# A change to a kernel

A Trainium2 kernel in raw Bass. Each change is traced through the code before it is run; then its result is given, and at the end why.

## The inputs

From the reference program:

~~~python
D_MODEL = 1024
BATCH = 1
SEQ = 256
DEPTH = 1
CTX_LEN = 256
GRID_W = 64
GDN_HEADS = 8
GDN_DK = 64
GDN_DV = 64
SSD_HEADS = 8
SSD_HEADDIM = 64
SSD_GROUPS = 2
SSD_STATE = 128
CONV_W = 5
CHUNK = 64
N_EXPERTS = 32
TOP_K = 4
D_EXPERT = 1024
SWIGLU_LIMIT = 7.0
SWIGLU_ALPHA = 1.702
MOE_BLOCK = 256
EPS = 1e-6
GDN_QK = GDN_HEADS * GDN_DK
GDN_V = GDN_HEADS * GDN_DV
GDN_CONV_CH = 2 * GDN_QK + GDN_V
GDN_COLS = GDN_CONV_CH + GDN_V + 4 * GDN_HEADS
SSD_INNER = SSD_HEADS * SSD_HEADDIM
SSD_BC = SSD_GROUPS * SSD_STATE
SSD_CONV_CH = SSD_INNER + 2 * SSD_BC
SSD_COLS = SSD_CONV_CH + SSD_INNER + 2 * SSD_HEADS
IN_COLS = GDN_COLS + SSD_COLS
D_MIX = GDN_V + SSD_INNER
kernel_name = "hybrid_gdn_ssd_moe_diffusion_layer"
~~~

The reference program's inputs, by name, type and shape:

~~~text
x: float32 [1, 256, 1024]
c: float32 [1, 1024]
ctx: float32 [1, 256, 1024]
c_ctx: float32 [1024]
w_ada: float32 [1, 1024, 6144]
b_ada: float32 [1, 6144]
norm_pre_mix: float32 [1, 1024]
norm_post_mix: float32 [1, 1024]
norm_pre_ffn: float32 [1, 1024]
norm_post_ffn: float32 [1, 1024]
w_in: float32 [1, 1024, 3632]
gdn_conv_w: float32 [1, 5, 1536]
gdn_A_log: float32 [1, 2, 8]
gdn_dt_bias: float32 [1, 2, 8]
gdn_norm_w: float32 [1, 64]
ssd_conv_w: float32 [1, 5, 1024]
ssd_conv_b: float32 [1, 1024]
ssd_A_log: float32 [1, 2, 8]
ssd_dt_bias: float32 [1, 2, 8]
ssd_D: float32 [1, 8]
ssd_norm_w: float32 [1, 512]
w_out: float32 [1, 1024, 1024]
w_router: float32 [1, 1024, 32]
b_router: float32 [1, 32]
w_gate: float32 [1, 32, 1024, 1024]
b_gate: float32 [1, 32, 1024]
w_up: float32 [1, 32, 1024, 1024]
b_up: float32 [1, 32, 1024]
w_down: float32 [1, 32, 1024, 1024]
b_down: float32 [1, 32, 1024]
~~~

## The kernel

This version passes the check below. Parts that the changes do not touch are left out, as marked.

~~~python
from contextlib import ExitStack
import concourse.bass as bass
from concourse import mybir
F32 = mybir.dt.float32
BF16 = mybir.dt.bfloat16
I32 = mybir.dt.int32
ALU = mybir.AluOpType
ACT = mybir.ActivationFunctionType
AX = mybir.AxisListType
P = 128
D = 1024
KT = D // P
CTX = SEQ = 256
ROWS, GRID_W = 4, 64
H = 8
C = 64
NT = 4
# ... lines 18 to 26 left out
LEVELS = (2, 4, 8, 16, 32)
# ... lines 28 to 34 left out
FM = ([("k", i, True) for i in range(4)] + [("q", i, False) for i in range(4)]
      + [("v", i, True) for i in range(4)] + [("xs", i, True) for i in range(4)]
      + [("b", i, True) for i in range(2)] + [("c", i, False) for i in range(2)])
NFM = len(FM)
NKQ = 8
TURNED = []
for _i in range(NKQ, NFM):
    if FM[_i][0] in ("v", "xs", "b"):
        TURNED.append(_i)
    if NKQ + 2 <= _i < NKQ + 6:
# ... lines 45 to 50 stand in the diff
    for name, n in (("ident", 128), ("pick", 2), ("eps", 1), ("lnq", 1), ("zero", 1),
                    ("tri", 256), ("neg", 256), ("same", 128), ("row", 256),
                    ("qmask", 5 * 256), ("rowb", 128),
                    ("before", 128), ("ones", 128), ("slots", 128), ("iota32", 32),
                    ("eye96", 32)):
        CONSTS[name] = (at, n)
# ... lines 57 to 59 left out
NFIRST = CONSTS["tri"][0]
# ... lines 61 to 72 left out
    def mark(self, *step):
        self.n += 1
        if step:
            key = (self.name,) + step
            assert self.book.new.get(key, (self.sem_name,))[0] == self.sem_name, step
            self.book.new[key] = (self.sem_name, self.n)
        return self.sem, 1
    def own(self):
        return self.sem, self.n if self.turn is None else self.turn * self.per + self.n
    def at(self, who, *step, back=0, turn=None):
        name, value = self.book.old.get((who,) + step) or self.book.new.get((who,) + step) or (f"{who}_dry", 1)
        assert self.book.dry or (who,) + step in self.book.old, (who, step)
        if name in self.book.per_old:
            value = ((self.turn if turn is None else turn) - back) * self.book.per_old[name] + value
        return self.sems(name), value
# ... lines 88 to 94 left out
def view(ap, *dims):
    names = "abcdef"[:len(dims)]
    if len(dims) == 1:
        return ap
    return ap.rearrange(f"p ({' '.join(names)}) -> p {' '.join(names)}",
                        **{n: d for n, d in zip(names[:-1], dims[:-1])})
def lay_out_sbuf():
    at = {}
    def put(base, *items):
        for name, n in items:
            assert name not in at
            at[name] = (base, n)
            base += n
        assert base <= ARENA, (base, items)
        return base
# ... lines 110 to 113 left out
    g = put(ops, ("ada", 2 * 4096), ("modp", 4 * 512), ("modq", 512), ("nrm", 6 * 512), ("wsm", 384))
    late = ops + 14336
    assert g <= late
    put(late, ("xmT", KT * 768), ("win", 3 * 1024), ("pad", 2 * 520), ("conv", 2 * 512), ("xh", D), ("sc", 256))
    g = put(ops, ("MT", 2 * 2048), ("attnT", 2048), ("DT", 4 * 512))
    assert g == at["modp"][0]
    g = put(g, ("X0", 1024), ("XT0", 1024), ("Q", 1024), ("XTf", 2048), ("Xn", 512), ("Tn", 512))
    assert g == late
    put(g, ("kdS", 4096), ("US", 4096), ("WT", 2048), ("keG", 4 * 512))
    free = CONSTS["qmask"][0]
# ... lines 124 to 130 stand in the diff
    at["ahead1"] = (at["h"][0], 4096)
    e = put(e, ("ahead0", 4096), ("ring", PIECES * 4096))
    assert at["ahead2"][0] + 4096 == at["h"][0] and at["ahead1"][0] + 4096 == at["route"][0]
    put(at["ring"][0] + 3 * 4096, ("wout", KT * D), ("yt", 4 * 512), ("mixT", KT * 256))
    assert at["wout"][0] >= at["O"][0] + 1024 and at["yt"][0] >= at["kdS"][0] + 8192
    e = put(CONSTS["tri"][0], ("bst", D), ("b_part01", D), ("wr", 256))
    assert e <= CONSTS["before"][0]
    put(CONSTS["tri"][0], ("hid", 4 * 512))
    put(CONSTS["tri"][0], ("passed", BLOCKS * 32))
    put(at["cols"][0], ("b_part2", 512))
    put(at["cols"][0], ("hid4", 512))
# ... lines 142 to 144 left out
AT = lay_out_sbuf()
def layer_program(nc, book, x, ctx, consts, cc, b_ada, w_ada, wfm, wz, wsm, cols, small, wrow, w_out, w_router,
                  w_gate, w_up, w_down, b_gate, b_up, b_down, out):
    stack = ExitStack()
    with stack:
        arena = stack.enter_context(nc.sbuf_tensor("arena", [P, ARENA], F32))
        intab = stack.enter_context(nc.sbuf_tensor("intab", [1, 112], I32))
        ps = [stack.enter_context(nc.psum_tensor(f"bank{i}", [P, 512], F32))[:, :] for i in range(8)]
# ... lines 153 to 157 left out
        def area(name, lo=0, n=None):
            base, size = AT[name]
            n = size - lo if n is None else n
            assert lo + n <= size, name
            return arena[:, base + lo:base + lo + n]
        def const(name, lo=0, n=None):
            base, size = CONSTS[name]
            return area("const", base + lo, size - lo if n is None else n)
        ident = const("ident")
# ... lines 167 to 169 left out
        eye64, eye32, group = area("eye64"), area("eye32"), area("group")
        qmask = view(const("qmask"), 5, 2, 128)
# ... lines 172 to 178 left out
        dskip, gnw = area("small", 64, 8), area("small", 72, 64)
# ... lines 180 to 186 left out
        zs = view(area("z"), 4, 512)
# ... lines 188 to 239 left out
        MT = view(area("MT"), 2, 32, C)
        X0, XT0, Q = (view(area(n), 2, 16, 32) for n in ("X0", "XT0", "Q"))
        XTf = view(area("XTf"), 32, C)
        Xn, Tn = (view(area(n), 16, 32) for n in ("Xn", "Tn"))
        keG = view(area("keG"), 4, H, C)
        WT = [view(area("WT", 1024 * t, 1024) if t < 2 else area("kT", 1024 * (t - 2), 1024), 4, 2, 128) for t in range(NT)]
        attnT = view(area("attnT"), 2, 2, H, C)
        Z8, Y8 = (view(area(n), 4, 8, 8) for n in ("Z8", "Y8"))
# ... lines 248 to 253 stand in the diff
        tric = view(area("tric"), 2, C)
        steps = ([view(area("attnT", 512 * G, 512), H, C) for G in range(4)] + [view(area("Q", 512 * G, 512), H, C) for G in range(2)]
# ... lines 256 to 262 stand in the diff
        SSt = view(area("Q"), 2, 512)
        mix = view(area("mix"), 2, D)
# ... lines 265 to 269 left out
        dskip_eye = area("XT0", 512, 512)
# ... lines 271 to 345 left out
        def _(sp):
# ... lines 347 to 390 left out
            for i in range(3, NFM):
                sp.wait_ge(*L.at("pe", "fm", i - 3))
# ... lines 393 to 396 left out
                    load_ada(use)
            L.stage("proj")
# ... lines 399 to 405 stand in the diff
            load("wout0", wout[:, 0:4], w_out_v[:, 0:4])
            for m, b in enumerate((b_gate, b_up, b_down)):
# ... lines 408 to 414 left out
            def piece(n, first, expert):
                m, c = order[n]
                place = (PIECES * first + n) % PLACES
                src = halves[m][bass.ds(expert, 1), c].rearrange("e p n -> p (e n)")
                sp.dma_start(places[place], src).then_inc(sems(f"in_place{place}"), 16)
# ... lines 420 to 472 left out
        def _(pe):
# ... lines 474 to 679 left out
            def unit(b, u):
# ... lines 681 to 752 stand in the diff
                            for par in range(2):
                                for half in range(2):
                                    r = slice(64 * half, 64 * half + 64)
                                    last = mm(ps[half][64 * par:64 * par + 64, 256 * d + 64 * hp:256 * d + 64 * hp + 64],
                                              keG[r, 2 * (t % 2) + d, 2 * hp + par, :], XTf[r, 16 * d + 8 * (t % 2) + 2 * hp + par, :],
# ... lines 758 to 765 stand in the diff
                                last = mm(ps[2 + d][r, 64 * head:64 * head + 64], XTf[r, 16 * d + 8 * (t % 2) + head, :],
                                          v_tm[r, t, 64 * head:64 * head + 64], start=True, stop=True)
# ... lines 768 to 777 stand in the diff
                    for half in range(2):
                        r = slice(64 * half, 64 * half + 64)
                        last = mm(bk[r, 64 * head:64 * head + 64], gA[r, 2 + t, ch:ch + 1].broadcast_to([64, 64]),
# ... lines 781 to 786 stand in the diff
                            r = slice(64 * half, 64 * half + 64)
                            tokens = slice(128 * t + 64 * half, 128 * t + 64 * half + 64)
                            last = mm(ps[7][r, 64 * (2 * t + g):64 * (2 * t + g) + 64],
                                      bT[:, g, 256 + 128 * t + 64 * half:320 + 128 * t + 64 * half], cT[:, g, tokens], start=True, stop=True)
                last.then_inc(*L.mark("cb"))
            def ssd_input(n, d):
                t, half = divmod(step_of(n, d), 2)
# ... lines 794 to 801 left out
            pe.wait_ge(*L.at("act", "pad", NFM - 1))
# ... lines 803 to 827 stand in the diff
            pe.wait_ge(*L.at("dve", "srel", 1))
            for n in range(8):
                if n:
                    pe.wait_ge(*L.at("dve", "S", n))
                    for head in range(H):
                        hp, par = divmod(head, 2)
                        r = slice(64 * par, 64 * par + 64)
                        for d in range(2):
                            t, half = divmod(step_of(n, d), 2)
# ... lines 837 to 1085 left out
        def _(act):
# ... lines 1087 to 1153 left out
            def silu_of(i):
# ... lines 1155 to 1157 left out
                dst = {"k": kT, "q": qT, "b": bT, "c": cT}[kind][:, j] if kind in "kqbc" else conv[:, i % 2, 0:w]
                f(dst, conv[:, i % 2, 0:w], ACT.Silu).then_inc(*L.mark("silu", i))
            def turned_of(i):
# ... lines 1161 to 1163 left out
                dst = {"k": k_tm, "v": v_tm, "xs": xs_tm, "b": b_tm}[kind][:, :, 128 * j:128 * j + 128]
                f(dst, view(ps[4 + n % 2][:, :], 4, 128), ACT.Copy).then_inc(*L.mark("turned", i))
            for i in range(NFM + 1):
# ... lines 1167 to 1175 left out
                if i == NKQ + 1:
                    for m in range(NKQ):
                        act.wait_ge(*L.at("pe", "ssq", m))
                        bk = ps[(2, 6, 4, 5)[m % 4]]
# ... lines 1180 to 1193 left out
                if ADA_AT <= i < ADA_AT + 8:
# ... lines 1195 to 1198 left out
                    f(modq, ps[3][:, :], ACT.Copy).then_inc(*L.mark("mod", use))
                if NKQ + 1 < i < NFM:
# ... lines 1201 to 1205 left out
            act.nop().then_inc(*L.mark("end", "proj"))
            barrier(act, L, "proj")
# ... lines 1208 to 1228 stand in the diff
                    for half in range(2):
                        f(WT[t][:, :, :, 64 * half:64 * half + 64].rearrange("p h d c -> p d h c"), view(ps[half][:, :], 2, 4, C),
                          ACT.Copy, scale=-1.0).then_inc(*L.mark("WT", t))
                    if b == 0:
                        for d in range(2):
                            act.wait_ge(*L.at("pe", "U", 2 * t + d))
                            for half in range(2):
                                r = slice(64 * half, 64 * half + 64)
                                f(US[r, step_of(2 * t + half, d)], ps[2 + d][r, :], ACT.Copy).then_inc(*L.mark("U", 2 * t + d))
            def ssd_decay(G):
                act.wait_ge(*L.at("dve", "srel", G))
                f(sM[:, G], sM[:, G], ACT.Exp).then_inc(*L.mark("sDT", G))
            def ssd_steps(G):
                t, d = divmod(G, 2)
                act.wait_ge(*L.at("dve", "smt", G))
                for head in range(H):
                    f(sM[:, G, head], sM[:, G, head], ACT.Copy,
                      scale=sp_[:, 2 + t, 16 + 8 * d + head:17 + 8 * d + head]).then_inc(*L.mark("sM", G))
            def ssd_weigh(t, d):
                act.wait_ge(*L.at("pool", "wss"))
                act.wait_ge(*L.at("pe", "W", 3))
                for head in range(H):
                    f(xw[1][:, t - 2, d, head, :], xs_tm[:, t, 64 * head:64 * head + 64], ACT.Copy,
                      scale=wss[:, t, 8 * d + head:8 * d + head + 1]).then_inc(*L.mark("xw", t, d))
# ... lines 1253 to 1261 stand in the diff
            ssd_weigh(2, 0)
            for d in range(2):
                act.wait_ge(*L.at("pe", "BX", 0, d))
                f(SSt[:, d], ps[2 + d][:, :], ACT.Copy).then_inc(*L.mark("SS", 1, d))
            ssd_decay(2)
            ssd_weigh(3, 1)
            ssd_decay(3)
# ... lines 1269 to 1274 left out
            for t in range(2):
                act.wait_ge(*L.at("dve", "Oss", t))
                f(ssq[:, 8 * t:8 * t + 8], ngrp[:, t, 0:8], ACT.Sqrt, scale=1.0 / C, bias=const("eps")).then_inc(*L.mark("Or", t))
            act.wait_ge(*L.own())
            L.stage("ssd")
            def mixed_out(m, t):
                act.wait_ge(*L.at("pe", "mixT", m, t))
                src = view(ps[1][:, :], 4, 128)
                if m == 0:
                    f(mixT[:, 0:4, 128 * t:128 * t + 128], src, ACT.Copy).then_inc(*L.mark("mixT", m, t))
                else:
                    for k in range(4):
                        dst = mixT[:, 4 + k, :].rearrange("p (r w) -> p w r", r=ROWS)[:, 32 * t:32 * t + 32, :]
# ... lines 1288 to 1383 left out
        def _(dve):
# ... lines 1385 to 1545 left out
                v.tensor_tensor(DTs[G], view(ps[g_bank[G]][:, :], H, C), DTs[G], ALU.add).then_inc(*L.mark("rel", G))
            def couple(G):
# ... lines 1548 to 1551 left out
                for par in range(2):
# ... lines 1553 to 1556 left out
                    src = bk[:, 256:512] if t == 1 else bk[:, 0:256]
                    v.tensor_tensor(MT[:, b, u + par:u + 8:2], view(src, 4, C), DT_, ALU.mult).then_inc(*L.mark("MT", G))
            def pack_blocks(b):
                dve.wait_ge(*L.own())
                packed = view(area("tmp", 512, 512), 32, 16)
                for g in range(4):
                    src, of = MT[:, b, :, 16 * g:16 * g + 16], group[:, g:g + 1]
# ... lines 1564 to 1567 left out
                        v.scalar_tensor_tensor(out=packed, in0=src, scalar=of, in1=packed, op0=ALU.mult, op1=ALU.add).then_inc(*L.mark("packed", b))
                dve.wait_ge(*L.own())
                v.transpose(view(area("tmp", 0, 512), 16, 32), packed.rearrange("p u c -> p c u")).then_inc(*L.mark())
            def solve_rows(b):
                dve.wait_ge(*L.own())
                both = view(area("tmp", 0, 512), 16, 2, 16).rearrange("p c j r -> p j c r")
                for j in range(2):
                    blk = both[:, j]
                    for q in range(2):
                        e_ = slice(8 * q, 8 * q + 8)
# ... lines 1578 to 1586 left out
                for i in range(2, 8):
# ... lines 1588 to 1592 left out
                    v.tensor_reduce(Y8[:, :, i, 0:i], t_, AX.X, ALU.add).then_inc(*L.mark())
            def solve_corner(b):
                t_ = view(area("tmp"), 2, 8, 8, 8)
                dve.wait_ge(*L.own())
                for j in range(2):
                    v.tensor_tensor(t_[:, j], Y8[:, 2 * j].rearrange("p j k -> p k j").unsqueeze(2).broadcast_to([P, 8, 8, 8]),
                                    Z21[:, j].unsqueeze(1).broadcast_to([P, 8, 8, 8]), ALU.mult).then_inc(*L.mark())
                dve.wait_ge(*L.own())
                v.tensor_reduce(T1.rearrange("p a b c -> p (a b c)"), view(area("tmp"), 128, 8), AX.X, ALU.add).then_inc(*L.mark())
                dve.wait_ge(*L.own())
                for j in range(2):
                    v.tensor_tensor(t_[:, j], Y8[:, 2 * j + 1].unsqueeze(2).broadcast_to([P, 8, 8, 8]),
                                    T1[:, j].unsqueeze(1).broadcast_to([P, 8, 8, 8]), ALU.mult).then_inc(*L.mark())
            def solve_whole(b):
                t_ = view(area("tmp"), 2, 8, 8, 8)
                dve.wait_ge(*L.own())
                for j in range(2):
                    for q in range(2):
                        e_ = slice(8 * q, 8 * q + 8)
                        v.tensor_tensor(Ysym[:, j, e_, e_], Y8[:, 2 * j + q], Y8[:, 2 * j + q].rearrange("p j k -> p k j"), ALU.add).then_inc(*L.mark())
                    v.tensor_reduce(Ysym[:, j, 8:16, 0:8], t_[:, j], AX.X, ALU.add).then_inc(*L.mark())
                dve.wait_ge(*L.own())
                for j in range(2):
                    v.tensor_copy(Ysym[:, j, 0:8, 8:16], Ysym[:, j, 8:16, 0:8].rearrange("p r k -> p k r")).then_inc(*L.mark("Ysym", b))
            def spread_inverses(b):
# ... lines 1618 to 1643 stand in the diff
                if ADA_AT < i <= ADA_AT + 8:
                    row_out(i - ADA_AT + 3)
                if i == 2:
                    dve.wait_ge(*L.at("pe", "cum"))
                    for d in range(2):
                        for t in range(NT):
# ... lines 1650 to 1655 left out
                    v.tensor_tensor(Gs, Gc[:, :, 0:16], lnb, ALU.add).then_inc(*L.mark("Gs"))
                if i == NKQ + 2:
# ... lines 1658 to 1664 stand in the diff
                if i == SOLVE_AT + 1:
                    decay(2)
# ... lines 1667 to 1684 left out
            def quarter(i):
# ... lines 1686 to 1692 stand in the diff
            solve_rows(1)
# ... lines 1694 to 1705 stand in the diff
                cb = view(ps[7][:, 128 * (G // 2):128 * (G // 2) + 128], 2, C).unsqueeze(2).broadcast_to([P, 2, 4, C])
                s_ = sM[:, G].rearrange("p (g h) c -> p g h c", g=2)
                v.tensor_tensor(s_, s_, cb, ALU.mult).then_inc(*L.mark("smt", G))
            def ssd_state(n, d):
                dve.wait_ge(*L.at("pe", "BX", n, d))
# ... lines 1711 to 1720 stand in the diff
                ssd_couple(G)
            for n in range(4):
                t, d = divmod(n, 2)
                dve.wait_ge(*L.at("pe", "U", 4 + n))
                for half in range(2):
                    r = slice(64 * half, 64 * half + 64)
                    v.tensor_copy(US[r, step_of(4 + 2 * t + half, d)], ps[2 + n % 2][r, :]).then_inc(*L.mark("U", 4 + n))
            for n in range(8):
                if n:
                    dve.wait_ge(*L.at("pe", "WS", n))
                    if n < 4:
                        dve.wait_ge(*L.at("act", "U", 3))
# ... lines 1733 to 1747 left out
                        v.tensor_copy(nxt[:, 256 * d:256 * d + 256], ps[4 + d][:, 0:256]).then_inc(*L.mark("S", 1))
# ... lines 1749 to 1752 left out
                        v.tensor_tensor(nxt[:, c_], Se[:, n % 2, c_], ps[4 + d][:, 0:256], ALU.add).then_inc(*L.mark("S", n + 1))
# ... lines 1754 to 1762 left out
            def read_out(t):
# ... lines 1764 to 1766 left out
                for d in range(2):
                    for par in range(2):
                        e_ = eG[:, 2 + t, 8 * d + par:8 * d + 8:2].unsqueeze(2).broadcast_to([P, 4, C])
                        dst = (o_ if d == 0 else tmp).rearrange("p (a b c) -> p a b c", a=4, b=2)[:, :, par, :]
# ... lines 1771 to 2050 left out
        def _(pool):
# ... lines 2052 to 2054 left out
            for half, step in enumerate(("xmTA", "xmT")):
                pool.wait_ge(*L.at("act", step, 2))
                pool.wait_ge(*L.at("dve", step, 3))
                for r in range(ROWS):
                    four = slice(4 * half, 4 * half + 4)
                    dst = xmT[:, four, 512:768].rearrange("p k (w r) -> p k w r", r=ROWS)[:, :, :, r]
# ... lines 2061 to 2068 left out
                g_.tensor_copy(eye64[r], ident[r, 64 * half:64 * half + 64]).then_inc(*L.mark("eye64"))
# ... lines 2070 to 2072 left out
            g_.tensor_tensor(eye32, eye64[:, 0:32], eye64[:, 32:64], ALU.add).then_inc(*L.mark("eye32"))
# ... lines 2074 to 2092 left out
                g_.tensor_tensor(mX[:, d], mX[:, d], own[:, 2], ALU.subtract).then_inc(*L.mark("masks"))
            for i in range(NKQ):
                kind, j, both = FM[i]
                src = {"k": kT, "q": qT}[kind][:, j]
# ... lines 2097 to 2099 left out
            def start_decay(G):
# ... lines 2101 to 2103 left out
                g_.tensor_tensor(DTs[G], reach[:, d].unsqueeze(1).broadcast_to([P, H, C]),
                                 Gs[:, t, 8 * d:8 * d + 8].unsqueeze(2).broadcast_to([P, H, C]), ALU.subtract).then_inc(*L.mark("NG", G))
            def steps_of(G):
                t, d = divmod(G, 2)
                pool.wait_ge(*L.own())
                g_.tensor_tensor(steps[G], tric[:, d].unsqueeze(1).broadcast_to([P, H, C]),
                                 gA[:, t, 8 * d:8 * d + 8].unsqueeze(2).broadcast_to([P, H, C]), ALU.mult).then_inc(*L.mark("steps", G))
# ... lines 2111 to 2115 left out
            for i in range(NKQ):
                kind, j, both = FM[i]
                dst = {"k": kT, "q": qT}[kind][:, j]
                pool.wait_ge(*L.at("act", "rn", i))
                pool.wait_ge(*L.own())
                g_.tensor_tensor(dst, dst, norm_of(i), ALU.mult).then_inc(*L.mark("kT", i))
            pool.wait_ge(*L.at("dve", "row", 11))
            pool.wait_ge(*L.own())
# ... lines 2124 to 2129 stand in the diff
            pool.wait_ge(*L.at("dve", "eglb"))
            for par in range(2):
                r = slice(64 * par, 64 * par + 64)
                for c_ in range(8):
                    for d in range(2):
                        pool.wait_ge(*L.own())
                        g_.tensor_copy(eglS[r, step_of(c_, d), d], eglb[r, c_ % 2, c_ // 2, 8 * d + par:8 * d + 8:2]).then_inc(*L.mark("eglS"))
            pool.wait_ge(*L.at("pe", "row", 11))
# ... lines 2138 to 2143 stand in the diff
            L.stage("delta")
            def keg(G):
                t, d = divmod(G, 2)
                if G >= 4:
                    pool.wait_ge(*L.at("pe", "W", G // 2 - 2))
# ... lines 2149 to 2177 stand in the diff
                pool.wait_ge(*L.own())
                g_.tensor_tensor(sM[:, G], negc[:, d].unsqueeze(1).broadcast_to([P, H, C]),
# ... lines 2180 to 2194 stand in the diff
                g_.tensor_tensor(view(dskip_eye, H, C)[r], ident[r, 64 * half:64 * half + 64].unsqueeze(1).broadcast_to([64, H, C]),
                                 dskip[r].unsqueeze(2).broadcast_to([64, H, C]), ALU.mult).then_inc(*L.mark())
            def skip(t):
                pool.wait_ge(*L.at("act", "sM", 2 * t))
                pool.wait_ge(*L.own())
                s_ = sM[:, 2 * t].rearrange("p h c -> p (h c)")
                g_.tensor_tensor(s_, s_, dskip_eye, ALU.add).then_inc(*L.mark("skip", t))
            def ssd_fade(n, d):
                c_ = step_of(n, d)
                e_ = eglb[:, c_ % 2, c_ // 2, 16 + 8 * d:24 + 8 * d].unsqueeze(2).broadcast_to([P, H, C])
                pool.wait_ge(*L.at("act" if n == 1 else "dve", "SS", n, d))
                pool.wait_ge(*L.own())
                g_.tensor_tensor(view(state_of(n + 1)[:, d], H, C), view(state_of(n)[:, d], H, C), e_, ALU.mult).then_inc(*L.mark("SSe", n, d))
            fades = {1: ((1, 0), (1, 1)), 2: ((2, 0),), 3: ((2, 1),), 4: ((3, 0),), 5: ((3, 1), (4, 0)),
                     6: ((4, 1), (5, 0), (5, 1), (6, 0), (6, 1))}
            for n in range(1, 7):
                cur = S[:, n - 4] if n >= 4 else Sx
                pool.wait_ge(*L.at("dve", "S", n))
                e_ = eglS[:, n].rearrange("p a b -> p (a b)").unsqueeze(2).broadcast_to([P, 8, C])
                pool.wait_ge(*L.own())
                g_.tensor_tensor(view(Se[:, n % 2], 8, C), view(cur, 8, C), e_, ALU.mult).then_inc(*L.mark("Se", n))
# ... lines 2216 to 2287 left out
    def level(n, d, c, s):
        if d:
            c, s = s, c
        block = (c // (2 * n) == s // (2 * n)) & (c % (2 * n) >= n) & (s % (2 * n) < n)
        return (c == s) * 1.0 - block
# ... lines 2293 to 2307 left out
~~~

## The check

Each version is built for the chip and then run in the instruction-level simulator with its race detector on. The run must end, and the outputs must be finite and agree with the reference within bounds. A version can fail by a data race, a semaphore race, a deadlock, NaN or inf, wrong values, a read of memory that it has not written, or a refusal by the build. The simulator fills memory that was never written with NaN and refuses most reads of bytes that still belong to an earlier tile.

## Change 1, to the kernel above

~~~diff
--- before.py
+++ after.py
@@ -45,6 +45,7 @@
         TURNED.append(_i - NKQ - 2)
 ADA_AT = 1
 SOLVE_AT = 11
+GROUP_ORDER = (0, 2, 1, 3)
 CONSTS = {}
 def _const_layout():
     at = 0
@@ -124,7 +125,12 @@
     free = put(free, ("Z21", 128), ("T1", 128), ("own", 96), ("mX", 64), ("mQ", 64), ("tric", 128), ("eye64", 64), ("eye32", 32), ("group", 4))
     assert free <= CONSTS["qmask"][0] + 256 * LEVELS.index(16)
     put(CONSTS["qmask"][0] + 256 * LEVELS.index(32), ("negc", 128), ("negs", 128))
+    put(CONSTS["qmask"][0] + 256 * LEVELS.index(16), ("blocks", 128), ("edge", 32), ("off", 4))
     put(at["x"][0], ("tmp", 1024), ("Ysym", 512), ("Z8", 256), ("Y8", 256))
+    put(at["X0"][0], ("inv_t", 2048))
+    put(at["US"][0], ("inv0", 2048), ("inv", 2048))
+    put(at["kdS"][0], ("down0", 2048), ("down", 2048))
+    assert at["XT0"][0] == at["X0"][0] + 1024
     put(at["Xn"][0], ("O", 1024))
     e = put(keep, ("mix", 2 * D), ("h", 2 * D), ("hT", KT * 256), ("route", 1500), ("bias", 3 * 512), ("hp", 3 * D))
     at["ahead2"] = (at["rows"][0] + 2 * D, 4096)
@@ -248,6 +254,9 @@
         Z21, T1 = (view(area(n), 2, 8, 8) for n in ("Z21", "T1"))
         Ysym = view(area("Ysym"), 2, 16, 16)
         mX, mQ = (view(area(n), 2, 32) for n in ("mX", "mQ"))
+        blocks, edge, off = view(area("blocks"), 2, 4, 16), view(area("edge"), 2, 16), area("off")
+        inv_t, inv, down, inv0, down0 = (view(area(n), 32, C) for n in ("inv_t", "inv", "down", "inv0", "down0"))
+        steps_of_up = (down0, inv_t, down, inv0)
         kdS, US = view(area("kdS"), 8, 512), view(area("US"), 8, 512)
         S, Sx, Se = view(area("MT", 0, 2048), 4, 512), area("XT0", 0, 512), view(area("X0"), 2, 512)
         sM = DT
@@ -256,7 +265,6 @@
                  + [view(area(n), H, C) for n in ("Xn", "Tn")])
         g_bank = (6, 7, 6, 7, 0, 1, 4, 5)
         gram_bank = (2, 2, 6, 0)
-        p_bank = (2, 6)
         DTs = [DT[:, G] for G in range(4)] + [view(area("XTf", 512 * G, 512), H, C) for G in range(4)]
         xw = [view(area("MT", 2048, 2048), 2, 2, H, C), view(area("keG"), 2, 2, H, C)]
         SS = [view(area(n, lo, 1024), 2, 512) for n, lo in (("XTf", 0), ("XTf", 1024), ("k_tm", 0), ("k_tm", 1024))]
@@ -399,7 +407,7 @@
             sp.wait_ge(*L.own())
             sp.nop().then_inc(*L.mark("end", "proj"))
             barrier(sp, L, "proj")
-            sp.wait_ge(*L.at("dve", "XT0", 1))
+            sp.wait_ge(*L.at("dve", "inv", GROUP_ORDER[3]))
             load("x", xin, x.rearrange("(t p) d -> p t d", p=P))
             w_out_v = w_out.rearrange("(k p) n -> p k n", p=P)
             sp.wait_ge(*L.at("pe", "KV", 6))
@@ -681,72 +689,53 @@
                 return b[:, 128 * u:128 * u + 128]
             def quarter(i):
                 return slice(32 * i, 32 * i + 32)
-            def level_p(b):
+            def upward(n, g):
+                bank = ps[2 + GROUP_ORDER.index(g)]
+                if n == 0:
+                    pe.wait_ge(*L.at("pool", "masked", g))
+                    pe.wait_ge(*L.at("dve", "inv_t0", g))
+                    pe.wait_ge(*(L.at("dve", "MT", 3) if GROUP_ORDER.index(g) < 2 else L.at("dve", "rel", 7)))
+                elif n == 1:
+                    pe.wait_ge(*L.at("dve", "inv0", g))
+                    pe.wait_ge(*L.at("act", "up", 0, g))
+                elif n == 2:
+                    pe.wait_ge(*L.at("pool", "half", g))
+                else:
+                    pe.wait_ge(*L.at("act", "up", 2, g))
+                for u in range(8 * g, 8 * g + 8):
+                    for half in range(2):
+                        r = slice(64 * half, 64 * half + 64)
+                        last = mm(bank[r, 64 * (u % 8):64 * (u % 8) + 64], (down0[r, u, :] if n else MT[r, 0, u, :]),
+                                  (inv_t, inv0, inv_t, down)[n][r, u, :], start=True, stop=True)
+                last.then_inc(*L.mark("up", n, g))
+            def downward(n, g):
+                if n == 0:
+                    pe.wait_ge(*L.at("dve", "inv_t", g))
+                    pe.wait_ge(*(L.at("act", "WT", 1) if GROUP_ORDER.index(g) < 2 else L.at("act", "U", 3)))
+                elif n == 1:
+                    pe.wait_ge(*L.at("dve", "inv", g))
+                    pe.wait_ge(*L.at("dve", "down", g))
+                else:
+                    pe.wait_ge(*L.at("dve", "whole", n - 1, g))
+                for u in range(8 * g, 8 * g + 8):
+                    for half in range(2):
+                        r = slice(64 * half, 64 * half + 64)
+                        last = mm(ps[GROUP_ORDER.index(g)][r, 64 * (u % 8):64 * (u % 8) + 64], (down[r, u, :] if n else MT[r, 1, u, :]),
+                                  (inv_t, inv, XTf, XTf)[n][r, u, :], start=True, stop=True)
+                last.then_inc(*L.mark("down", n, g))
+            def solved(b):
                 if b == 0:
-                    pe.wait_ge(*L.at("dve", "MT", 3))
-                    pe.wait_ge(*L.at("pool", "eye32"))
-                    for d in range(2):
-                        mm(ps[2 + d], ident, eye32.unsqueeze(1).broadcast_to([P, 16, 32]), start=True, stop=False)
-                else:
-                    pe.wait_ge(*L.at("pool", "unit", 7))
-                    pe.wait_ge(*L.at("act", "XTd", 0))
-                pe.wait_ge(*L.at("dve", "X0", b))
-                for d in range(2):
-                    for u in range(16):
-                        for i in range(4):
-                            r = quarter(i)
-                            last = mm(ps[p_bank[b] + d][r, 32 * u:32 * u + 32], MT[r, b, 16 * d + u, 32 * (i % 2):32 * (i % 2) + 32],
-                                      X0[r, d, u, :], start=b == 1, stop=b == 1 or u == 15)
-                last.then_inc(*L.mark("P", b))
-            def level_x(b):
-                pe.wait_ge(*L.at("dve", "XT0", b))
-                pe.wait_ge(*L.at("dve", "Q", b))
-                for u in range(16):
-                    for d in range(2):
-                        for hh in range(2):
-                            r = quarter(2 * hh + d)
-                            last = mm(ps[4 + b][r, 32 * u:32 * u + 32], XT0[r, d, u, :], Q[r, d, u, :], start=True, stop=True)
-                last.then_inc(*L.mark("XQ", b))
-                if b == 0:
-                    pe.wait_ge(*L.at("dve", "MT", 5))
-                for d in range(2):
-                    for u in range(16):
-                        for i in range(4):
-                            r = quarter(i)
-                            last = mm(ps[6 + d][r, 32 * u:32 * u + 32], Q[r, d, u, :], XT0[r, d, u, :], start=True, stop=True)
-                last.then_inc(*L.mark("QX", b))
-            def last_product(b):
-                pe.wait_ge(*L.at("act", "Xn", b))
-                for u in range(16):
-                    for d in range(2):
-                        other = slice(32 - 32 * d, 64 - 32 * d)
-                        for hh in range(2):
-                            from_, to = quarter(2 * hh + d), quarter(2 * hh + 1 - d)
-                            last = mm(ps[4 + b][to, 32 * u:32 * u + 32], MT[from_, b, 16 * d + u, other], Xn[from_, u, :],
-                                      start=True, stop=True)
-                last.then_inc(*L.mark("T", b))
-            def last_level(b):
-                pe.wait_ge(*L.at("act", "Tn", b))
-                pe.wait_ge(*L.at("act", "XTd", b))
-                if b:
-                    pe.wait_ge(*L.at("dve", "XTd", b))
-                for u in range(16):
-                    for d in range(2):
-                        other = slice(32 - 32 * d, 64 - 32 * d)
-                        for hh in range(2):
-                            from_, to = quarter(2 * hh + 1 - d), quarter(2 * hh + d)
-                            last = mm(ps[4 + b][to, 32 * u:32 * u + 32], Tn[from_, u, :], XTf[from_, 16 * d + u, other],
-                                      start=True, stop=True)
-                last.then_inc(*L.mark("XTo", b))
-            def solved(b):
-                pe.wait_ge(*L.at("act", "XTo", b))
-                if b:
-                    pe.wait_ge(*L.at("dve", "XTo", 1))
-                else:
                     pe.wait_ge(*L.at("dve", "MT", 7))
                 for t in range(2 * b, 2 * b + 2):
                     pe.wait_ge(*L.at("pool", "keG", 2 * t + 1))
-                    if t:
+                    if b == 0:
+                        for g in GROUP_ORDER[:2] if t == 0 else GROUP_ORDER[2:]:
+                            pe.wait_ge(*L.at("pool", "whole", g))
+                        pe.wait_ge(*L.at("act", "up", 3, GROUP_ORDER[1]))
+                    else:
+                        for g in GROUP_ORDER[:2] if t == 2 else GROUP_ORDER[2:]:
+                            pe.wait_ge(*L.at("dve", "whole", 3, g))
+                    if t in (1, 3):
                         pe.wait_ge(*L.at("act", "WT", t - 1))
                     for d in range(2):
                         for hp in range(4):
@@ -758,8 +747,10 @@
                                               start=True, stop=True)
                     last.then_inc(*L.mark("W", t))
                     for d in range(2):
-                        if t:
-                            pe.wait_ge(*L.at("act" if t <= 2 else "dve", "U", 2 * t - 2 + d))
+                        if t in (1, 3):
+                            pe.wait_ge(*L.at("act" if t == 1 else "dve", "U", 2 * t - 2 + d))
+                        elif t == 2:
+                            pe.wait_ge(*L.at("dve", "whole", 3, GROUP_ORDER[2 + d]))
                         for head in range(H):
                             for half in range(2):
                                 r = slice(64 * half, 64 * half + 64)
@@ -768,10 +759,8 @@
                         last.then_inc(*L.mark("U", 2 * t + d))
             def ssd_decay(G):
                 t, d = divmod(G, 2)
-                bk = ps[(6, 4, 6, 6)[G]]
-                if G == 1:
-                    pe.wait_ge(*L.at("act", "XTo", 0))
-                elif G:
+                bk = ps[(6, 5, 6, 6)[G]]
+                if G > 1:
                     pe.wait_ge(*L.at("dve", "srel", (0, 2)[G - 2]))
                 for head in range(H):
                     ch = 16 + 8 * d + head
@@ -781,6 +770,7 @@
                                   tri[r, d, 64 * half:64 * half + 64], start=True, stop=True)
                 last.then_inc(*L.mark("sG", G))
             def ssd_gram():
+                pe.wait_ge(*L.at("act", "silu", NFM - 1))
                 for t in range(2):
                     for g in range(2):
                         for half in range(2):
@@ -803,25 +793,25 @@
             pe.wait_ge(*L.at("act", "turned", TURNED[-1]))
             for G in range(4, 8):
                 spread_decays(G)
-            level_p(0)
             pe.wait_ge(*L.at("pool", "kT", NKQ - 1))
             pe.wait_ge(*L.at("dve", "rel", 3))
             gram(2)
+            for g in GROUP_ORDER[:2]:
+                upward(0, g)
             gram(3)
-            pe.wait_ge(*L.at("dve", "rel", 7))
-            level_x(0)
-            last_product(0)
-            last_level(0)
+            for g in GROUP_ORDER[2:]:
+                upward(0, g)
+            for n in range(1, 4):
+                for g in GROUP_ORDER:
+                    upward(n, g)
+            pe.wait_ge(*L.at("dve", "MT", 7))
+            ssd_gram()
+            ssd_decay(0)
             solved(0)
-            level_p(1)
-            level_x(1)
-            last_product(1)
-            last_level(1)
-            pe.wait_ge(*L.at("act", "XTd", 1))
-            pe.wait_ge(*L.at("dve", "XTd", 1))
-            ssd_decay(0)
+            for n in range(4):
+                for g in GROUP_ORDER:
+                    downward(n, g)
             ssd_decay(1)
-            ssd_gram()
             solved(1)
             pe.wait_ge(*L.at("act", "WT", 3))
             pe.wait_ge(*L.at("dve", "U", 7))
@@ -1208,21 +1198,10 @@
             L.stage("delta")
             def quarter(i):
                 return slice(32 * i, 32 * i + 32)
-            def inverses(b):
-                act.wait_ge(*L.at("pe", "XQ", b))
-                f(Xn, view(ps[4 + b][:, :], 16, 32), ACT.Copy).then_inc(*L.mark("Xn", b))
-                act.wait_ge(*L.at("pe", "QX", b))
-                act.wait_ge(*L.at("pool", "XTf"))
-                for d in range(1 if b else 2):
-                    for i in range(4):
-                        r = quarter(i)
-                        f(XTf[r, 16 * d:16 * d + 16, 32 * (i % 2):32 * (i % 2) + 32], view(ps[6 + d][r, :], 16, 32), ACT.Copy).then_inc(*L.mark("XTd", b))
-                act.wait_ge(*L.at("pe", "T", b))
-                f(Tn, view(ps[4 + b][:, :], 16, 32), ACT.Copy, scale=-1.0).then_inc(*L.mark("Tn", b))
-                act.wait_ge(*L.at("pe", "XTo", b))
-                for hh, d in ((0, 0), (0, 1), (1, 0), (1, 1)) if b == 0 else ((0, 0), (0, 1)):
-                    r = quarter(2 * hh + d)
-                    f(XTf[r, 16 * d:16 * d + 16, 32 - 32 * d:64 - 32 * d], view(ps[4 + b][r, :], 16, 32), ACT.Copy).then_inc(*L.mark("XTo", b))
+            def upward(n):
+                for g in GROUP_ORDER:
+                    act.wait_ge(*L.at("pe", "up", n, g))
+                    f(steps_of_up[n][:, 8 * g:8 * g + 8], view(ps[2 + GROUP_ORDER.index(g)][:, :], 8, C), ACT.Copy).then_inc(*L.mark("up", n, g))
             def solutions(b):
                 for t in range(2 * b, 2 * b + 2):
                     act.wait_ge(*L.at("pe", "W", t))
@@ -1253,9 +1232,9 @@
             f(ssq[:, 0:1], const("eps"), ACT.Exp).then_inc(*L.mark())
             for G in range(4, 8):
                 decays(G)
-            inverses(0)
+            for n in range(4):
+                upward(n)
             solutions(0)
-            inverses(1)
             ssd_decay(0)
             ssd_decay(1)
             solutions(1)
@@ -1618,26 +1597,26 @@
                 src = view(area("tmp", 0, 512), 32, 16)
                 dve.wait_ge(*L.own())
                 v.transpose(src.rearrange("p u c -> p c u"), area("Ysym").rearrange("p (u c) -> p c u", c=16)).then_inc(*L.mark("turned", b))
-                dve.wait_ge(*L.at("pool", "masks"))
+                dve.wait_ge(*L.own())
+                dve.wait_ge(*L.at("pool", "blocks"))
                 if b:
-                    dve.wait_ge(*L.at("pe", "QX", b - 1))
-                dve.wait_ge(*L.own())
-                for dst, step in ((X0, "X0"), (XT0, "XT0")):
-                    for d in range(2):
-                        m_ = mX[:, d if step == "X0" else 1 - d]
-                        v.tensor_tensor(dst[:, d].rearrange("p u (b c) -> p u b c", b=2),
-                                        src[:, 16 * d:16 * d + 16, :].unsqueeze(2).broadcast_to([P, 16, 2, 16]),
-                                        m_.rearrange("p (b c) -> p b c", b=2).unsqueeze(1).broadcast_to([P, 16, 2, 16]),
-                                        ALU.mult).then_inc(*L.mark(step, b))
-            def level(b):
-                dve.wait_ge(*L.at("pe", "P", b))
-                for d in range(2):
-                    v.tensor_tensor(Q[:, d], view(ps[p_bank[b] + d][:, :], 16, 32), mQ[:, d].unsqueeze(1).broadcast_to([P, 16, 32]), ALU.mult).then_inc(*L.mark("Q", b))
-            def inverses(b):
-                dve.wait_ge(*L.at("pe", "QX", b))
-                for i in range(4):
-                    r = quarter(i)
-                    v.tensor_copy(XTf[r, 16:32, 32 * (i % 2):32 * (i % 2) + 32], view(ps[7][r, :], 16, 32)).then_inc(*L.mark("XTd", b))
+                    dve.wait_ge(*L.at("pool", "whole", GROUP_ORDER[3]))
+                else:
+                    dve.wait_ge(*L.at("pe", "fm", NFM - 1))
+                for dst, step in ((inv_t, "inv_t"), (inv, "inv")) if b else ((inv_t, "inv_t0"), (inv0, "inv0")):
+                    for g in GROUP_ORDER:
+                        m_ = blocks[:, g // 2 if dst is inv_t else 1 - g // 2]
+                        v.tensor_tensor(dst[:, 8 * g:8 * g + 8].rearrange("p u (b c) -> p u b c", b=4),
+                                        src[:, 8 * g:8 * g + 8, :].unsqueeze(2).broadcast_to([P, 8, 4, 16]),
+                                        m_.unsqueeze(1).broadcast_to([P, 8, 4, 16]), ALU.mult).then_inc(*L.mark(step, g))
+            def downward(n, g):
+                us = slice(8 * g, 8 * g + 8)
+                dve.wait_ge(*L.at("pe", "down", n, g))
+                if n == 0:
+                    v.tensor_tensor(down[:, us].rearrange("p u (b c) -> p u b c", b=4), view(ps[GROUP_ORDER.index(g)][:, :], 8, 4, 16),
+                                    off.unsqueeze(1).unsqueeze(3).broadcast_to([P, 8, 4, 16]), ALU.mult).then_inc(*L.mark("down", g))
+                else:
+                    v.tensor_tensor(XTf[:, us], view(ps[GROUP_ORDER.index(g)][:, :], 8, C), inv[:, us], ALU.add).then_inc(*L.mark("whole", n, g))
             for i in range(NFM + 1):
                 if i < NFM:
                     conv_of(i)
@@ -1658,7 +1637,7 @@
                     dve.wait_ge(*L.at("pe", "eglb"))
                     v.tensor_copy(eglb.rearrange("p a b c -> p (a b c)"), ps[6][:, 256:512]).then_inc(*L.mark("eglb"))
                     dve.wait_ge(*L.at("pool", "eye64"))
-                    v.tensor_reduce(group, eye64.rearrange("p (g c) -> p g c", g=4), AX.X, ALU.add).then_inc(*L.mark())
+                    v.tensor_reduce(group, eye64.rearrange("p (g c) -> p g c", g=4), AX.X, ALU.add).then_inc(*L.mark("group"))
                 if i == SOLVE_AT:
                     decay(0)
                     decay(1)
@@ -1686,7 +1665,6 @@
                 return slice(32 * i, 32 * i + 32)
             for G in range(4, 8):
                 decay(G)
-            level(0)
             for G in range(4, 8):
                 couple(G)
             pack_blocks(1)
@@ -1694,12 +1672,14 @@
             solve_corner(1)
             solve_whole(1)
             spread_inverses(1)
-            level(1)
-            inverses(1)
+            dve.wait_ge(*L.own())
+            for n in range(4):
+                for g in GROUP_ORDER:
+                    downward(n, g)
             def ssd_rel(G):
                 dve.wait_ge(*L.at("pe", "sG", G))
                 dve.wait_ge(*L.at("pool", "sNG", G))
-                v.tensor_tensor(sM[:, G], view(ps[(6, 4, 6, 6)[G]][:, :], H, C), sM[:, G], ALU.add).then_inc(*L.mark("srel", G))
+                v.tensor_tensor(sM[:, G], view(ps[(6, 5, 6, 6)[G]][:, :], H, C), sM[:, G], ALU.add).then_inc(*L.mark("srel", G))
             def ssd_couple(G):
                 dve.wait_ge(*L.at("act", "sDT", G))
                 dve.wait_ge(*L.at("pe", "cb"))
@@ -1711,10 +1691,6 @@
                 dve.wait_ge(*L.at("pool", "SSe", n, d))
                 dst = state_of(n + 1)[:, d]
                 v.tensor_tensor(dst, dst, ps[2 + d][:, :], ALU.add).then_inc(*L.mark("SS", n + 1, d))
-            dve.wait_ge(*L.at("pe", "XTo", 1))
-            for hh, d in ((1, 0), (1, 1)):
-                r = quarter(2 * hh + d)
-                v.tensor_copy(XTf[r, 16 * d:16 * d + 16, 32 - 32 * d:64 - 32 * d], view(ps[5][r, :], 16, 32)).then_inc(*L.mark("XTo", 1))
             for G in range(2):
                 ssd_rel(G)
             for G in range(2):
@@ -2124,6 +2100,13 @@
             g_.memset(area("Y8"), 0.0).then_inc(*L.mark())
             pool.wait_ge(*L.own())
             g_.memset(view(area("Y8"), 4, 64)[:, :, 0:64:9], 1.0).then_inc(*L.mark("Y8"))
+            pool.wait_ge(*L.at("dve", "group"))
+            g_.tensor_tensor(edge, mX[:, :, 0:16], mX[:, :, 16:32], ALU.add).then_inc(*L.mark())
+            g_.tensor_scalar(off, group, -1.0, None, ALU.add).then_inc(*L.mark())
+            for d in range(2):
+                pool.wait_ge(*L.own())
+                g_.tensor_tensor(blocks[:, d], edge[:, d].unsqueeze(1).broadcast_to([P, 4, 16]),
+                                 group.unsqueeze(2).broadcast_to([P, 4, 16]), ALU.mult).then_inc(*L.mark("blocks"))
             pool.wait_ge(*L.at("act", "ekd"))
             pool.wait_ge(*L.own())
             g_.tensor_tensor(ekdb, ekd[:, :, 0:16], beta, ALU.mult).then_inc(*L.mark())
@@ -2138,6 +2121,11 @@
             for G in range(4, 8):
                 steps_of(G)
                 start_decay(G)
+            pool.wait_ge(*L.at("dve", "packed", 0))
+            pool.wait_ge(*L.own())
+            for g in GROUP_ORDER:
+                e_ = MT[:, 0, 8 * g:8 * g + 8].rearrange("p u (b c) -> p u b c", b=4)
+                g_.tensor_tensor(e_, e_, off.unsqueeze(1).unsqueeze(3).broadcast_to([P, 8, 4, 16]), ALU.mult).then_inc(*L.mark("masked", g))
             pool.wait_ge(*L.own())
             pool.nop().then_inc(*L.mark("end", "proj"))
             barrier(pool, L, "proj")
@@ -2149,29 +2137,28 @@
                 pool.wait_ge(*L.own())
                 g_.tensor_tensor(keG[:, G % 4], view(k_tm[:, t], H, C),
                                  eG[:, t, 8 * d:8 * d + 8].unsqueeze(2).broadcast_to([P, H, C]), ALU.mult).then_inc(*L.mark("keG", G))
-            def unit_diagonal(G):
-                t, d = divmod(G, 2)
-                u = MT[:, t // 2, 16 * d + 8 * (t % 2):16 * d + 8 * (t % 2) + 8]
-                pool.wait_ge(*L.at("dve", "packed", G // 4))
-                for half in range(2):
-                    pool.wait_ge(*L.own())
-                    g_.affine_select(out=u, in_=u, compare_op=ALU.not_equal, fill=1.0, base=-64 * half,
-                                     pattern=[[0, H], [-1, C]], channel_multiplier=1).then_inc(*L.mark("unit", G))
             def last_decays(t):
                 for d in range(2):
                     pool.wait_ge(*L.own())
                     g_.tensor_tensor(view(kdS[:, 2 * t + d], H, C), view(k_tm[:, t], H, C),
                                      ekdb[:, t, 8 * d:8 * d + 8].unsqueeze(2).broadcast_to([P, H, C]), ALU.mult).then_inc(*L.mark("kdS", t))
+            for g in GROUP_ORDER:
+                us = slice(8 * g, 8 * g + 8)
+                pool.wait_ge(*L.at("act", "up", 1, g))
+                g_.tensor_tensor(inv_t[:, us], inv_t[:, us], inv0[:, us], ALU.add).then_inc(*L.mark("half", g))
             for G in range(4):
                 keg(G)
             pool.wait_ge(*L.at("dve", "MT", 7))
-            pool.wait_ge(*L.own())
-            g_.memset(area("XTf"), 0.0).then_inc(*L.mark("XTf"))
-            pool.wait_ge(*L.at("dve", "XT0", 1))
+            for g in GROUP_ORDER:
+                us = slice(8 * g, 8 * g + 8)
+                pool.wait_ge(*L.at("act", "up", 3, g))
+                pool.wait_ge(*L.own())
+                g_.tensor_tensor(XTf[:, us], inv_t[:, us], inv0[:, us], ALU.add).then_inc(*L.mark("whole", g))
+            pool.wait_ge(*L.at("dve", "inv", GROUP_ORDER[3]))
+            for t in range(2):
+                last_decays(t)
             for G in range(4, 8):
-                unit_diagonal(G)
-            for t in range(NT):
-                last_decays(t)
+                keg(G)
             for G in range(4):
                 t, d = divmod(G, 2)
                 pool.wait_ge(*L.at("dve", "MT", 4 + G))
@@ -2180,15 +2167,16 @@
                                  Gc[:, 2 + t, 16 + 8 * d:24 + 8 * d].unsqueeze(2).broadcast_to([P, H, C]), ALU.subtract).then_inc(*L.mark("sNG", G))
             pool.wait_ge(*L.own())
             g_.tensor_tensor(wss, ekd[:, :, 16:32], sp_[:, :, 16:32], ALU.mult).then_inc(*L.mark("wss"))
-            for t in range(2):
-                g_.tensor_tensor(view(zs[:, t], H, C), view(zs[:, t], H, C), gnw.unsqueeze(1).broadcast_to([P, H, C]), ALU.mult).then_inc(*L.mark("zg", t))
-            for G in range(4, 8):
-                keg(G)
-            pool.wait_ge(*L.at("pe", "T", 1))
+            pool.wait_ge(*L.at("pe", "down", 0, GROUP_ORDER[3]))
             for t, d in ((0, 0), (1, 1), (1, 0), (0, 1)):
                 pool.wait_ge(*L.own())
                 g_.tensor_tensor(xw[0][:, t, d], view(xs_tm[:, t], H, C),
                                  wss[:, t, 8 * d:8 * d + 8].unsqueeze(2).broadcast_to([P, H, C]), ALU.mult).then_inc(*L.mark("xw", t, d))
+            pool.wait_ge(*L.at("pe", "down", 3, GROUP_ORDER[3]))
+            for t in range(2, NT):
+                last_decays(t)
+            for t in range(2):
+                g_.tensor_tensor(view(zs[:, t], H, C), view(zs[:, t], H, C), gnw.unsqueeze(1).broadcast_to([P, H, C]), ALU.mult).then_inc(*L.mark("zg", t))
             for half in range(2):
                 r = slice(64 * half, 64 * half + 64)
                 pool.wait_ge(*L.own())
~~~

### Trace

1. The diff, hunk by hunk.
 - `GROUP_ORDER = (0, 2, 1, 3)`: order of unit groups; a group is units 8g to 8g+7.
 - Layout: `blocks, edge, off` at qmask level 16; `inv_t` over X0+XT0; `inv0, inv` over US; `down0, down` over kdS.
 - Views and `steps_of_up`; `p_bank` goes. SP's wait becomes `dve inv`.
 - PE: `upward` (banks 2-5), `downward` (banks 0-3), new `solved` waits; `ssd_decay(1)` moves from bank 4 to 5; `ssd_gram` moves earlier with a `silu` wait.
 - ACT: `upward` copies. DVE: `spread_inverses`, `downward`, the `group` mark. Pool: `blocks`, `masked`, `half`, `whole`, and reordered `last_decays`, `keG`, `xw`.

2. Space. At level 16 (offset 768), 128+32+4 = 164 words sit below 1024, where `negc` starts. `inv_t` needs 2048 words; X0 and XT0 are adjacent and asserted so. US and kdS are 4096 each, so two 2048s fit each. No growth.

3. Algebra for b=0. With A the block inverse, `inv_t`=A and `inv0`=Aᵀ (mask d, then 1-d, as X0 and XT0 had). `off = group - 1` is 0 on the own 16-block and -1 elsewhere, so masked MT is the negated off-block part. up 0 gives E = -L_off·A in `down0`. up 1 gives EᵀAᵀ in `inv_t`; `half` adds Aᵀ. up 2 and up 3 multiply by Eᵀ twice; `whole` sums to (I+Eᵀ+Eᵀ²+Eᵀ³)Aᵀ. Four blocks make E⁴ zero, so the series is complete.

4. b=1: `down` masks L·A after the product, which equals the same E since A is block diagonal. Then XTf = EᵀX + Aᵀ three times, a Horner form of the same series. The values agree.

5. PSUM for `upward`. Bank 2+index: groups 0, 2 use banks 2, 3, released by `MT` 3 (the gram of tile 1 sits at bank 2 on); groups 1, 3 use banks 4, 5, released by `rel` 7, the last decay read of bank 5. Each later n waits for the previous copy: n=1 on `act up 0 g`, n=2 on `pool half g`, itself after `act up 1 g`, n=3 on `act up 2 g`. This closes.

6. PSUM for `downward`. Banks 0, 1 wait `act WT 1`; banks 2, 3 wait `act U 3`. n=1 waits `dve down g`, later n `dve whole n-1 g`. `ssd_decay(1)` on bank 5 follows `solved(0)`, which waited for `whole` of group 3, hence for `act up 3 3`. `ssd_decay(0)` on bank 6 and `ssd_gram` on bank 7 follow `MT` 7. Closed.

7. Projection aliases. `xmT` (6144 words from kdS) overlaps `inv0` exactly in its last 2048 words; `spread_inverses(0)` waits `pe fm NFM-1` first. The place in the DVE loop where that call sits is left out, so whether this wait can stall the projection cannot be settled from the printed lines.

8. In-place steps. `inv_t` is overwritten by ACT's up 1 after PE's up 0 of that group. `inv0` is overwritten by up 3, and PE's up 2 waited `pool half g`, so Pool's earlier read is finished. `XTf` is written by Pool after `MT` 7, when the decay tiles in it are used. `spread_inverses(1)` rewrites `inv_t` after `pool whole` 3, the last. Closed.

9. kdS. `last_decays` for t=0, 1 fill slots 0-3 (`down0`) after `dve inv 3`, which follows `whole` 3 and so all reads of `down0`. Slots 4-7 (`down`) wait `pe down 3` of the last group. `xw[0]` over MT's b=1 half waits `pe down 0` of the last group. `keG(4..7)` wait `pe W 0` or `W 1`. Closed.

10. US against `inv`, tiles 2 and 3. DVE's `US[r, step_of(4 + 2 * t + half, d)]` waits `pe U 4`; PE issues it after `whole 3` of groups 0 and 2 and, through the `elif t == 2` wait, of group 1. For d=1 it also waits group 3. `step_of` is left out, but states used for output are kept for n of 4 and up, so each direction takes the first four chunks first and these writes land on steps 4-7, the `inv` half. The reads are finished; closed.

11. US against `inv0`, tiles 0 and 1. ACT runs `f(US[r, step_of(2 * t + half, d)], ps[2 + d][r, :], ACT.Copy)`. A step is 512 words and so is a group of `inv0`, so step s overlays group s. For t=0, d=0, taking forward steps in chunk order, half 0 writes step 0 and half 1 writes step 1, partitions 64-127. For d=1 the steps in reverse are 3 and 2. Thus tile 0 alone overwrites parts of all four groups.

12. Question: has Pool finished reading `inv0` of groups 1 and 3 by then? The reader is `g_.tensor_tensor(XTf[:, us], inv_t[:, us], inv0[:, us], ALU.add)`, in order 0, 2, 1, 3. PE's `solved(0)` at t=0 waits `for g in GROUP_ORDER[:2]`, that is whole 0 and whole 2, plus `act up 3` of group 2, `keG` 1 and `MT` 7. The waits for whole 1 and whole 3 come only at t=1.

13. The chain to ACT: W 0 is marked, ACT waits `pe W 0` and writes WT; PE issues U 0 and U 1 at t=0 (no wait there, since the conditions are `t in (1, 3)` and `t == 2`); ACT waits `pe U 0`, then writes US step 1. The lines of `solutions` between its waits and writes are all printed, and none waits on Pool. PE's waits carry Pool's count only up to whole 2. If that count is k, whole 1 brings k+1, and nobody on this path waits for it.

14. Could a reverse edge exist instead? Pool's whole 1 waits only `act up 3 1`, before ACT's `solutions(0)`. So Pool's read of `inv0` group 1 and ACT's write of US step 1 have no order either way; the same holds for group 3 and U 1. The Trainium architecture page states that engines run in parallel and order only through semaphores, so queue position gives nothing across Pool and ACT.

15. Would time hide it? After whole 2, PE still runs 32 W products and 16 U products, and ACT runs two WT copies, while Pool needs one more 512-column add. The bytes are therefore likely right in practice, so wrong values are not the first sign; the missing order is.

16. Remaining places. `x` is loaded after `inv` of the last group, after the last read of `tmp`. `GROUP_ORDER[3]` is group 3, the last marked. The new Pool adds have SBUF operands only. `masked` follows `packed` 0, the last DVE read of that MT half. No cycle shows among the printed waits.

17. Weighing. One fault is unconditional in the wait graph if forward steps follow chunk order: ACT's tile-0 U copy over `inv0` groups 1 and 3, against Pool's `whole` read. The unseen position of `spread_inverses(0)` is the lesser uncertainty. The forecast is a data race on SBUF.

Verdict before the run: it fails with a data race (chance of passing: 27 in 100).

### Result

The version failed with a data race.

~~~text
RaceCondition: Single-core race (core 0)
WRITE(arena) without proper synchronization with prior op READ(arena) which is Pool instruction #125, but this WRITE is only synchronized with Pool instructions through #124.
Prior Instruction I-6201 :  PL TensorTensor wait:S[pool_delta]>=10 out=[dt.float32@arena_set+37769:[[53093, 128], [1, 512]]] in=[dt.float32@arena_set+34697:[[53093, 128], [1, 512]], dt.float32@arena_set+44937:[[53093, 128], [1, 512]]] op=AluOpType.add  update:S[pool_delta]++1
Current Instruction I-4163 : ACT Activation out=[dt.float32@arena_set+3442889:[[53093, 64], [1, 512]]] in=[dt.float32@bank2_set+32768:[[512, 64], [1, 512]], 0, 1, 0] func=ActivationFunctionType.Copy  update:S[act_delta]++1
~~~

## Trying a fix

Steps 11 to 14 found it. Pool #125 is `whole` of group 1, reading `inv0` at 44937; ACT I-4163 writes address 3442889, or 64 * 53093 + 44937, US step 1, covered only through #124. ACT must wait for the last `whole`; PE's products of tile 0 need not.

~~~diff
--- before.py
+++ after.py
@@ -1210,4 +1210,5 @@
                           ACT.Copy, scale=-1.0).then_inc(*L.mark("WT", t))
                     if b == 0:
+                        act.wait_ge(*L.at("pool", "whole", GROUP_ORDER[3]))
                         for d in range(2):
                             act.wait_ge(*L.at("pe", "U", 2 * t + d))
~~~

Group 3 is the last `whole`, so its count covers the `inv0` reads of every group before any U copy, U 1 included. Pool needs only `act up 3`, `MT` 7 and earlier work for it, all ahead of `solutions(0)`, so the wait makes no cycle and takes no space. The remaining risk is a later race that this one hid, in the reordered kdS, keG or xw work; the printed waits appear to cover those. Chance of passing: 83 in 100.

The patched version passed the check.

The pass confirms that ACT's U copies had lacked Pool's order; the patched version was not run on a chip. The patch cures the fault with one line and undoes nothing. It gives up overlap between ACT's first U copy, whose group 0 was already covered, and Pool's adds for groups 1 and 3. At t=1 the wait is redundant. Only PE's products of tile 0 can do without the last `whole`: those of tile 1 read groups 1 and 3 of `XTf`, and `solved(0)` already waits for both. Making `solved(0)` wait for all four groups at t=0 would serve, but holds W 0 too.

## Why change 1 failed

The rule comes from the message and from the Trainium skill's architecture page: engines order only through semaphores, and unsynced access is a real hazard. ACT inherits through PE no more of Pool's count than PE's waits have carried to PE. Before the change the same copy was safe, because `US` held no operand of the solve. On a chip an early write would spoil XTf; not run.

The trace in hindsight. The forecast of a data race was right. Steps 11 to 13 decided it: steps of `US` overlay groups of `inv0`, and PE carries Pool's count only to `whole` of group 2.

Step 14 is false where it says whole 1 "waits only `act up 3 1`": the loop also has `pool.wait_ge(*L.own())`, printed as a wait for 10, and it stands behind `MT` 7. The missing order is unaffected.

Step 11 leaned on the left-out `step_of`; the message settles chunk 1 forward at step 1, while the reverse order stays inferred. Step 15's "likely right in practice" is a guess that no run shows. Step 7's doubt about the unseen call site is eased by the pass of the patched version, which also orders the group 3 overlap named in step 14.

To carry over. When a change lays scratch over a buffer that another engine fills later, check that each of the filler's writes is ordered, by its own waits or through another engine's, after the last access to the bytes that it covers, and not merely after those groups whose results the consumer needs.
